# A change to a kernel

A Trainium2 kernel in raw Bass for eight cores. Each change is traced through the code before it is run; then its result is given, and at the end why.

## The inputs

From the reference program:

~~~python
D_MODEL = 1024
BATCH = 1
SEQ = 1024
DEPTH = 1
N_POOL_GROUPS = 4
POOL_WINDOWS = (2, 4, 8, 16)
D_POOL = D_MODEL // 2
POOL_GROUP_DIM = D_POOL // N_POOL_GROUPS
HEAD_DIM = 64
D_ATTN = D_MODEL - D_POOL
N_HEADS = D_ATTN // HEAD_DIM
D_MIX = D_POOL + D_ATTN
D_IN = D_POOL + 3 * D_ATTN
D_FF = ((8 * D_MODEL // 3 + 255) // 256) * 256
CONV_WIDTH = 3
Q_BLOCK = 128
N_MOD = 6
EPS = 1e-6
kernel_name = "hybrid_pool_stickbreaking_convffn_adaln"
_drawn_inputs = setup_inputs
def setup_inputs(seed: int = 0) -> dict:
    key = jax.random.key(seed)
    ks = jax.random.split(key, 20)
    f32 = jnp.float32
    n = lambda k, shape, s: jax.random.normal(k, shape, f32) * s
    return {
        "x": n(ks[0], (BATCH, SEQ, D_MODEL), 1.0),
        "c": n(ks[1], (BATCH, D_MODEL), 1.0),
        "ada_w": n(ks[2], (DEPTH, D_MODEL, N_MOD * D_MODEL), 0.5 * D_MODEL ** -0.5),
        "ada_b": n(ks[3], (DEPTH, N_MOD * D_MODEL), 0.02),
        "norm1_g": 1.0 + n(ks[4], (DEPTH, D_MODEL), 0.05),
        "w_in": n(ks[5], (DEPTH, D_MODEL, D_IN), D_MODEL ** -0.5),
        "pool_w": n(ks[6], (DEPTH, N_POOL_GROUPS, POOL_GROUP_DIM, POOL_GROUP_DIM), POOL_GROUP_DIM ** -0.5),
        "pool_b": n(ks[7], (DEPTH, N_POOL_GROUPS, POOL_GROUP_DIM), 0.02),
        "pool_scale": 1.0 + n(ks[8], (DEPTH, D_POOL), 0.1),
        "q_norm_g": 1.0 + n(ks[9], (DEPTH, HEAD_DIM), 0.05),
        "k_norm_g": 1.0 + n(ks[10], (DEPTH, HEAD_DIM), 0.05),
        "attn_out_g": 1.0 + n(ks[11], (DEPTH, N_HEADS, HEAD_DIM), 0.05),
        "w_out": n(ks[12], (DEPTH, D_MIX, D_MODEL), D_MIX ** -0.5),
        "norm2_g": 1.0 + n(ks[13], (DEPTH, D_MODEL), 0.05),
        "w_up": n(ks[14], (DEPTH, D_MODEL, 2 * D_FF), D_MODEL ** -0.5),
        "conv_w": n(ks[15], (DEPTH, CONV_WIDTH, 2 * D_FF), CONV_WIDTH ** -0.5),
        "conv_b": n(ks[16], (DEPTH, 2 * D_FF), 0.02),
        "w_down": n(ks[17], (DEPTH, D_FF, D_MODEL), D_FF ** -0.5),
    }
def setup_inputs(seed=0):
    import zlib
    import numpy as np
    out = dict(_drawn_inputs(seed))
    spreads = {}
    factors = {'norm1_g': 3.821,
     'pool_b': 8.0,
     'pool_scale': 3.098,
     'q_norm_g': 8.0,
     'k_norm_g': 8.0,
     'attn_out_g': 5.294,
     'norm2_g': 3.852,
     'conv_b': 8.0}
    for name, (base, spread) in spreads.items():
        noise = np.random.default_rng([zlib.crc32(name.encode()), seed]).standard_normal(out[name].shape)
        drawn = base * np.exp(spread * noise) if base else spread * noise
        out[name] = __import__('jax').numpy.asarray(drawn.astype(out[name].dtype))
    for name, factor in factors.items():
        out[name] = (out[name] * factor).astype(out[name].dtype)
    return out
~~~

## The kernel

This version passes the check below. Parts that the changes do not touch are left out, as marked.

~~~python
from contextlib import ExitStack
import numpy as np
import concourse.bass as bass
from concourse import mybir
F32 = mybir.dt.float32
F32R = mybir.dt.float32r
BF16 = mybir.dt.bfloat16
U32 = mybir.dt.uint32
ALU = mybir.AluOpType
ACT = mybir.ActivationFunctionType
AXIS = mybir.AxisListType
P = 128
CORES = 8
S = 1024
D = 1024
KT = D // P
DP = 512
GROUPS = 4
POOL_WINDOWS = (2, 4, 8, 16)
HEADS, HD = 8, 64
PAIRS = HEADS * HD // P
DFF = 2816
FT = DFF // P
NB = S // P
CONV_HALO = 2
HALO = 18
Q = P + CONV_HALO
OWN = P + HALO
QOFF = HALO - CONV_HALO
EPS = 1e-6
MASKED = -1e30
ABS_BITS = 0x7FFFFFFF
CH = 1024
HALF = 512
UNIT_HEADS = ((0, 3), (3, 6), (6, 8))
UNIT_COLS = tuple((a * Q, b * Q) for a, b in UNIT_HEADS)
NU = len(UNIT_HEADS)
SCALE1, SHIFT1, GATE1, SHIFT2, SCALE2, GATE2 = range(6)
ADA_ORDER = (1, 0, 2, 3, 4, 5)
QUARTERS, GATE2_STEPS = 4, 3
KEYS_FIRST, VALUES_FIRST = (1, 2, 3, 4, 0), 3
EARLY = len(KEYS_FIRST)
X_ORDER = (1, 2, 0, 3, 4, 5, 6, 7)
X_NTH = {b: n + 1 for n, b in enumerate(X_ORDER)}
K_NTH = {b: n + 1 for n, b in enumerate(KEYS_FIRST + (5, 6, 7))}
KBUFS = 5
XBUFS = 5
X_HOME = {**{b: (b, XBUFS + b) for b in range(EARLY)}, 5: (0, 1), 6: (2, 3), 7: (4, XBUFS + 4)}
FILL = [(kind, b, k) for kind, b in (("k", 5), ("v", 5), ("k", 6), ("v", 6), ("k", 7), ("v", 7)) for k in range(KT)]
FILL_TO = {1: (5, 10), 2: (15, 20), 3: (25, 30), 4: (34, 39), 5: (44, 48)}
POOL_IN = 1
DOWN_LAG = 2
SUMS_IN = ((16, 17), (18, 19, 20, 21), (22, 23, 24, 25), (26, 27, 28, 29), (30, 31, 32, 33), (34, 35, 36, 37), (38, 39), ())
OUT_FIRST = 3
KEY_ROWS_IN = ((2,), (3, 4), (5,), (6,), (), (7,), (), ())
VALUE_ROWS_IN = ((0, 1), (2, 3), (4,), (5,), (6,), (7,), (), ())
GATE2_IN = {6: 0, 9: 1, 12: 2, 15: 3}
FIRST = (("c", KT), ("ident", P))
PAR = (("expmask", NB), ("valid", 1), ("ada_b", 5 * KT), ("n1", KT), ("n2", KT), ("pool_b", GROUPS), ("pool_s", GROUPS),
       ("out_g", PAIRS), ("q_g", 1), ("k_g", 1), ("conv_w", 3 * 2 * FT), ("conv_b", 2 * FT))
TAB = (("headavg", P), ("keep", Q), ("invcnt", GROUPS * Q))
TAB2 = (("tri", P), ("mask0", Q), ("mask1", Q))
def columns_of(fields):
    cols, end = {}, 0
    for name, n in fields:
        cols[name] = slice(end, end + n)
        end += n
    return cols, end
FIRST_COL, FIRST_END = columns_of(FIRST)
PAR_COL, PAR_END = columns_of(PAR)
TAB_COL, TAB_END = columns_of(TAB)
# ... lines 72 to 81 left out
        s += [("ada", n) for n in SUMS_IN[b]]
    s += [("out", m) for m in range(OUT_FIRST)] + [("ada", n) for n in SUMS_IN[6]]
    s += [("out", m) for m in range(OUT_FIRST, KT)]
    for f in range(FT):
        s += [("gate", f), ("val", f), ("down", f)]
        if f % 2 and f < 2 * QUARTERS:
            s += [("gate2", f - 1), ("gate2", f)]
    return s
STREAM = weight_stream()
ROWS_IN = ("x", "xr")
RING0 = 5
RING1 = 16
def hybrid_layer(nc, w, cb, xb, xr, xo, first, par, tab, tab2, g2b, pw, out):
    with ExitStack() as ctx:
        base = (nc.sbuf_base + 31) // 32 * 32
        top = [base]
        def at(name, shape, dt, off):
            return nc.alloc_sbuf_tensor_at(name, shape, dt, offset=off)
        def take(nbytes):
            off = top[0]
            top[0] = (off + nbytes + 31) // 32 * 32
            assert top[0] <= 229368, top[0]
            return off
        def new(name, shape, dt=F32):
            n = 4 if dt != BF16 else 2
            for d in shape[1:]:
                n *= d
            return at(name, shape, dt, take(n))
        first_sb, par_sb, tab_sb = new("first", [P, FIRST_END]), new("params", [P, PAR_END]), new("tables", [P, TAB_END])
        ones = new("ones", [P, P])
        tri, negones = new("tri_r", [P, P], F32R), new("negones", [P, P], F32R)
        zeros_b, ident_b = new("zeros_b", [P, 512], BF16), new("ident_b", [P, P], BF16)
        mask_b = [new(f"mask_b{b}", [P, Q], BF16) for b in range(2)]
        c_act, c_row = new("c_act", [P, KT]), new("c_row", [P, D])
        mod_sum = new("mod_sum", [P, 5 * KT])
        modc = new("modc", [P, 5 * KT])
        gain = new("gain", [P, 2 * KT])
        qk_gain = new("qk_gain", [P, 1])
        x_own = new("x_own", [P, KT, OWN])
        ring = [new(f"ring{j}", [P, CH]) for j in range(RING0)]
        kv_at = take(4 * KT * HALF * 4)
        wk_hi, wk_lo, wv_hi, wv_lo = (at(name, [P, KT, HALF], F32R, kv_at + KT * HALF * 4 * j)
                                      for j, name in enumerate(("wk_hi", "wk_lo", "wv_hi", "wv_lo")))
        ring += [at(f"ring{RING0 + j}", [P, CH], F32, kv_at + 4 * CH * j) for j in range(RING1)]
        x_at = take(2 * XBUFS * KT * P * 4)
        x_buf = lambda name, j, shape, dt, off=0: at(name, shape, dt, x_at + 4 * KT * P * j + off)
        x_hi = [x_buf(f"x_hi{b}", X_HOME[b][0], [P, KT, P], F32R) for b in range(NB)]
        x_lo = [x_buf(f"x_lo{b}", X_HOME[b][1], [P, KT, P], F32R) for b in range(NB)]
        v_rows = [x_buf(f"v_rows{b}", XBUFS + b % 4, [P, HALF], F32, HALF * 4 * (b // 4)) for b in range(NB)]
        h_at = take(4 * KT * OWN)
        h_own, mix = at("h_own", [P, KT, OWN], F32, h_at), at("mix", [P, KT, Q], F32, h_at)
        sq = at("sq", [P, KT, OWN], F32, h_at)
        win_a = at("win_a", [P, GROUPS, OWN], F32, h_at)
        win_b = at("win_b", [P, GROUPS, OWN], F32, h_at + 4 * GROUPS * OWN)
        xss, rstd_x = new("xss", [P, NB]), new("rstd_x", [P, NB])
        shift_b = new("shift_b", [P, 2 * HALF])
        q_pad = new("q_pad", [P, HEADS, Q])
        k_at = take(KBUFS * HALF * 4)
        k_rows = [at(f"k_rows{j}", [P, HALF], F32, k_at + HALF * 4 * j) for j in range(KBUFS)]
        kn_at = take(2 * HALF * 4)
        kn = [at(f"kn{j}", [P, HALF], F32, kn_at + HALF * 4 * j) for j in range(2)]
        ksq = kn
        kT_at = take(2 * HALF * 4)
        kT = [at(f"kT{j}", [P, HALF], F32, kT_at + HALF * 4 * j) for j in range(2)]
        ksum, krstd = new("ksum", [P, HEADS]), new("krstd", [P, HEADS])
        shift_sum = [at("shift_sum_k", [P, HALF], F32, k_at), at("shift_sum_v", [P, HALF], F32, kT_at + HALF * 4)]
        rstd_own = at("rstd_own", [P, OWN], F32, kT_at + HALF * 4)
        tab2_sb = at("tables2", [P, TAB2_END], F32, kn_at + HALF * 4)
        u_cols = new("u_cols", [P, GROUPS, OWN])
        z_at = take(8 * HEADS * Q * 4)
        zbuf = lambda name, j, dt=F32: at(name, [P, HEADS * Q], dt, z_at + HEADS * Q * 4 * j)
        soft, loss, later, attn = zbuf("soft", 0), zbuf("loss", 1), zbuf("later", 2), zbuf("attn", 3)
        loss_hi, loss_lo = zbuf("loss_hi", 4, F32R), zbuf("loss_lo", 5, F32R)
        later_hi, later_lo = zbuf("later_hi", 6, F32R), zbuf("later_lo", 7, F32R)
        ring += [at(f"w_key{j}", [P, CH], F32, z_at + 4 * CH * j) for j in range(KT // 2)]
        ring += [at(f"w_query{j}", [P, CH], F32, z_at + 4 * CH * (KT // 2 + j)) for j in range(KT // 2)]
        qsq = at("qsq", [P, PAIRS * Q], F32, z_at)
        wpool, gate2_b = x_buf("wpool", 0, [P, GROUPS, P], F32), x_buf("gate2_b", 2, [P, D], F32)
        acc = [x_buf(f"gate2_acc{j}", 3, [P, 2, 256], F32, 2048 * j) for j in range(2)]
        osq = x_buf("osq", XBUFS + 4, [P, PAIRS * Q], F32)
        x2T, h2 = zbuf("x2T", 0), zbuf("h2", 1)
        sq2 = zbuf("sq2", 2)
        x2_rows = at("x2_rows", [P, D], F32, z_at + HEADS * Q * 4 * 3)
        out_rows = at("out_rows", [P, D], F32, z_at + HEADS * Q * 4 * 4)
        rstd2 = at("rstd2", [P, Q], F32, z_at + HEADS * Q * 4 * 5)
        wd_hi = [x_buf(f"wd_hi{n}", j, [P, D], F32R) for n, j in enumerate((0, 1, 4))]
        wd_lo = [x_buf(f"wd_lo{n}", XBUFS + j, [P, D], F32R) for n, j in enumerate((0, 1, 4))]
        ffn_at = z_at + HEADS * Q * 4 * 6
        ffn = lambda name, j, n=2, dt=F32: [at(f"{name}{i}", [P, P], dt, ffn_at + 4 * P * (j + i)) for i in range(n)]
        cgate, cval, silu, ff = ffn("cgate", 0), ffn("cval", 2), ffn("silu", 4), ffn("ff", 6)
        ff_hi, ff_lo = ffn("ff_hi", 8, 1 + DOWN_LAG, F32R), ffn("ff_lo", 9 + DOWN_LAG, 1 + DOWN_LAG, F32R)
        ps = ctx.enter_context(nc.psum_tensor("ps", [P, 8, 512], F32))
        KP, VP, KTB, Z0, O0 = 0, 1, 2, 3, 6
        def c_(name, a=0, b=None):
            t, sl = ((par_sb, PAR_COL[name]) if name in PAR_COL else (tab_sb, TAB_COL[name]) if name in TAB_COL else
                     (first_sb, FIRST_COL[name]))
            return t[:, sl.start + a:(sl.stop if b is None else sl.start + b)]
        def bc(ap, shape, axis):
            return ap.unsqueeze(axis).broadcast_to(shape)
        ident, headavg = c_("ident"), c_("headavg")
        def sem(name):
            return ctx.enter_context(nc.semaphore(name))
        s_cb, s_first = sem("c_rows_in"), sem("first_in")
        s_par, s_avg, s_tab, s_tab2 = sem("params_in"), sem("head_average_in"), sem("tables_in"), sem("copied_tables_in")
        s_xo, s_g2b, s_pw, s_out = (sem("x_own_in"), sem("gate2_bias_in"), sem("pool_weights_in"), sem("rows_stored"))
        s_ring = [sem(f"ring_in{j}") for j in range(len(ring))]
        s_fill, s_later0, s_setup = sem("fills_done"), sem("later_cleared"), sem("constants_ready")
        s_cact, s_crow = sem("c_act_ready"), sem("c_row_ready")
        s_adasum, s_g2sum = sem("modulation_summed"), sem("gate2_summed")
        s_gain, s_shift, s_mod, s_g2 = (sem("gain_ready"), sem("shift_ready"), sem("modulation_ready"),
                                        sem("gate2_piece_ready"))
        s_sq, s_ms, s_msread, s_rstd = (sem("own_squares_ready"), sem("own_mean_squares_ready"),
                                        sem("own_mean_squares_read"), sem("own_rstd_ready"))
        s_ownnorm, s_hown = sem("own_x_normed"), sem("h_own_ready")
        s_xhi, s_xlo = sem("x_hi_ready"), sem("x_split")
        s_xsq, s_rstdln, s_rstdx = sem("row_squares_summed"), sem("row_rstd_half"), sem("row_rstd_ready")
        s_wkhi, s_wklo, s_wvhi, s_wvlo = (sem("wk_hi_ready"), sem("wk_split"), sem("wv_hi_ready"), sem("wv_split"))
        s_shk, s_shv = sem("shift_products_k_summed"), sem("shift_products_v_summed")
        s_shps, s_shb = sem("shift_row_in_psum"), sem("shift_row_ready")
        s_qk, s_used = sem("q_products"), sem("u_weights_used")
        s_qsq, s_qms, s_qrstd, s_qpad, s_ucols = (sem("q_squared"), sem("q_mean_squares"), sem("q_rstd"), sem("q_ready"),
                                                  sem("u_ready"))
        s_k, s_v, s_kev, s_vev = sem("k_in_psum"), sem("v_in_psum"), sem("k_rows_ready"), sem("v_rows_ready")
        s_kraw, s_vraw = sem("k_raw_out_of_psum"), sem("v_raw_out_of_psum")
        s_ksq, s_ksum, s_krstd, s_kn = sem("k_squared"), sem("k_square_sums"), sem("k_rstd"), sem("k_normed")
        s_kturn, s_kT = sem("k_turned"), sem("kT_ready")
        s_z, s_abs, s_exp, s_ln, s_loss = (sem("scores_ready"), sem("abs_ready"), sem("exp_ready"), sem("softlog_ready"),
                                           sem("loss_ready"))
        s_losshi, s_losslo, s_laterhi, s_laterlo = (sem("loss_hi_ready"), sem("loss_lo_ready"), sem("later_hi_ready"),
                                                    sem("later_lo_ready"))
        s_later, s_e, s_attn, s_av = sem("later_ready"), sem("exponent_ready"), sem("attn_ready"), sem("attn_used")
        s_pool, s_pooled, s_y, s_mixp = (sem("pool_step"), sem("pooled_ready"), sem("pool_map_in_psum"),
                                         sem("pool_mix_ready"))
        s_osq, s_oms, s_orstd, s_mixo = sem("o_squared"), sem("o_mean_squares"), sem("o_rstd"), sem("o_mix_ready")
        s_proj, s_x2, s_sq2, s_ms2, s_rstd2, s_h2a, s_h2 = (
            sem("out_proj_in_psum"), sem("x2_ready"), sem("x2_squared"), sem("x2_mean_squares"), sem("x2_rstd"),
            sem("h2_scaled"), sem("h2_ready"))
        s_xturn, s_xrows = sem("x2_turned"), sem("x2_rows_ready")
        s_gate, s_val = sem("gate_in_psum"), sem("val_in_psum")
        s_cbase, s_ctap, s_conv = sem("conv_base_ready"), sem("conv_tap_added"), sem("conv_ready")
        s_silu, s_ff, s_ffhi, s_fflo = sem("silu_ready"), sem("ff_ready"), sem("ff_hi_ready"), sem("ff_lo_ready")
        s_wdhi, s_wdlo, s_down = sem("wd_hi_ready"), sem("wd_split"), sem("down_used")
        s_fin, s_rows = sem("ffn_gated"), [sem(f"out_quarter{j}_ready") for j in range(QUARTERS)]
        s_dchain = sem("vector_chain")
        slot_of, fill_of, prev_in = {}, {}, {}
        kv_end = STREAM.index(("out", OUT_FIRST))
        W_SLOT = RING0 + RING1
        fills, holder, n_ring = [0] * len(ring), {}, 0
        for n, chunk in enumerate(STREAM):
            if chunk[0] == "wk":
                j = W_SLOT + chunk[1]
            elif chunk[0] == "q":
                j = W_SLOT + KT // 2 + chunk[1]
            elif n < kv_end:
                j = n_ring % RING0
                n_ring += 1
            else:
                m = (n - kv_end) % (RING0 + RING1)
                j = RING0 + m if m < RING1 else (n_ring + m - RING1) % RING0
            slot_of[chunk], prev_in[chunk] = j, holder.get(j)
# ... lines 242 to 244 left out
        def arrived(chunk):
            return s_ring[slot_of[chunk]], fill_of[chunk]
# ... lines 247 to 256 left out
        def raw(chunk, k=None):
            t = ring[slot_of[chunk]]
            return t[:, :] if k is None else t[:, P * k:P * k + P]
        def half_of(kind, k):
            return raw((kind, k // 2))[:, HALF * (k % 2):HALF * (k % 2) + HALF]
        def flat(ap):
            return ap.rearrange("p a b -> p (a b)")
        def uc(g):
            return slice(*UNIT_COLS[g])
        def zps(g):
            a, b = UNIT_COLS[g]
            return ps[:, Z0 + g, 0:b - a]
        def k_ps(b):
            return ps[:, (Z0 + 2, VP, O0, O0 + 1, KP)[b] if b < EARLY else KP, :]
        def v_ps(b):
            return ps[:, (VP, O0, O0 + 1, KP)[b] if b < 4 else VP, :]
        def proj_ps(m):
            return ps[:, KP + m // 3, Q * (m % 3):Q * (m % 3) + Q]
        def y_ps(g):
            return ps[:, VP if g < 3 else KP, Q * (g % 3):Q * (g % 3) + Q]
        def quarter(j):
            return slice(256 * j, 256 * j + 256)
        def residual(engine, j):
            cols = quarter(j)
            return engine.tensor_tensor(out_rows[:, cols], out_rows[:, cols], x2_rows[:, cols], ALU.add)
        def x_cols(b):
            if b == 0:
                return x_own[:, :, HALO:], x_hi[0][:, :, :], x_lo[0][:, :, :]
            return raw(("x", b)), flat(x_hi[b][:, :, :]), flat(x_lo[b][:, :, :])
        def up_ps(f, half):
            return ps[:, Z0 + f % 3 if half == 0 else (KTB, O0, O0 + 1)[f % 3], 0:Q]
        gate2_tile = {j: f for f, j in GATE2_IN.items()}
        def gate2_ps(f):
            return ps[:, (KTB, O0, O0 + 1)[f % 3], 256:512]
# ... lines 291 to 331 left out
        def _(pool):
# ... lines 333 to 337 left out
            def chained(ins):
                ins.then_inc(s_pool, 1)
                steps[0] += 1
                pool.wait_ge(s_pool, steps[0])
            def pooling():
# ... lines 343 to 353 left out
                for win, g0 in ((a, 0), (b, 1)):
                    chained(g_.tensor_tensor(win[:, g0::2, QOFF:], win[:, g0::2, QOFF:], inv[:, g0::2, :], ALU.mult))
                    g_.tensor_tensor(u[:, g0::2, QOFF:], win[:, g0::2, QOFF:], u[:, g0::2, QOFF:],
                                     ALU.subtract).then_inc(s_pooled, 1)
            def gate2_sums(j):
                a, summed = acc[j % 2], GATE2_STEPS * j
# ... lines 360 to 379 left out
            for b in range(NB - 1):
                for g in range(NU):
                    pool.wait_ge(s_loss, NU * b + g + 1)
                    if b:
                        pool.wait_ge(s_laterlo, NU * (b - 1) + g + 1)
                    g_.tensor_tensor(later[:, uc(g)], later[:, uc(g)], loss[:, uc(g)], ALU.add).then_inc(s_later, 1)
                if b == POOL_IN:
                    pooling()
# ... lines 388 to 397 left out
        def _(act):
# ... lines 399 to 402 left out
            def wk_high(k):
                act.wait_ge(*arrived(("wk", k // 2)))
                act.wait_ge(s_gain, k + 1)
                a_.activation(wk_hi[:, k, :], half_of("wk", k), ACT.Identity, scale=gain[:, k:k + 1]).then_inc(s_wkhi, 1)
            def wv_high(k):
                act.wait_ge(*arrived(("wv", k // 2)))
                a_.activation(wv_hi[:, k, :], half_of("wv", k), ACT.Identity, scale=gain[:, k:k + 1]).then_inc(s_wvhi, 1)
            def x_high(b):
                if b == 0:
                    act.wait_ge(s_xo, 16)
                else:
                    act.wait_ge(*arrived(("x", b)))
                if b >= EARLY:
                    act.wait_ge(s_v, {5: 2, 6: 4, 7: 5}[b])
                src, hi, _ = x_cols(b)
                a_.activation(hi, src, ACT.Identity).then_inc(s_xhi, 1)
            def own_squares():
                a_.activation(sq[:, :, :], x_own[:, :, :], ACT.Square).then_inc(s_sq, 1)
            def own_rstd():
                act.wait_ge(s_ms, 1)
                a_.activation(rstd_own[:, :], ps[:, KTB, 0:OWN], ACT.Ln, bias=EPS, scale=1.0 / D).then_inc(s_msread, 1)
                act.wait_ge(s_msread, 1)
                a_.activation(rstd_own[:, :], rstd_own[:, :], ACT.Exp, scale=-0.5).then_inc(s_rstd, 1)
            def own_tile(k):
                act.wait_ge(s_ownnorm, 1)
                act.wait_ge(s_shift, k + 1)
                n = KT * SHIFT1 + k
                a_.activation(h_own[:, k, :], h_own[:, k, :], ACT.Identity, scale=gain[:, k:k + 1],
                              bias=modc[:, n:n + 1]).then_inc(s_hown, 1)
            def row_rstd(b):
                act.wait_ge(*arrived(("xr", b)))
                a_.activation(raw(("xr", b)), raw(("xr", b)), ACT.Square, accum_out=xss[:, b:b + 1]).then_inc(s_xsq, 1)
                act.wait_ge(s_xsq, b + 1)
                a_.activation(rstd_x[:, b:b + 1], xss[:, b:b + 1], ACT.Ln, bias=EPS, scale=1.0 / D).then_inc(s_rstdln, 1)
                act.wait_ge(s_rstdln, b + 1)
                a_.activation(rstd_x[:, b:b + 1], rstd_x[:, b:b + 1], ACT.Exp, scale=-0.5).then_inc(s_rstdx, 1)
            def shift_row(half):
                act.wait_ge(s_shps, half + 1)
                a_.activation(shift_b[:, HALF * half:HALF * half + HALF], ps[:, KTB, :], ACT.Identity).then_inc(s_shb, 1)
            def query_squares():
                act.wait_ge(s_qk, KT)
                for bank, n, lo in ((Z0, 3 * Q, 0), (Z0 + 1, Q, 3 * Q)):
                    a_.activation(qsq[:, lo:lo + n], ps[:, bank, 0:n], ACT.Square).then_inc(s_qsq, 1)
            def query_rstd():
                for j, (bank, n, lo) in enumerate(((Z0 + 2, 3 * Q, 0), (KTB, Q, 3 * Q))):
                    act.wait_ge(s_qms, j + 1)
                    a_.activation(qsq[:, lo:lo + n], ps[:, bank, 0:n], ACT.Ln, bias=EPS).then_inc(s_qrstd, 1)
                act.wait_ge(s_qrstd, 2)
                a_.activation(qsq[:, :], qsq[:, :], ACT.Exp, scale=-0.5).then_inc(s_qrstd, 1)
            def pooled_input(j, bank, a, b):
                act.wait_ge(s_used, (3, 4)[j])
                a_.activation(u_cols[:, a:b, :], ps[:, bank, 0:(b - a) * OWN].rearrange("p (g t) -> p g t", t=OWN),
                              ACT.Identity).then_inc(s_ucols, 1)
            def key_raw(b):
                act.wait_ge(s_k, K_NTH[b])
                a_.activation(k_rows[b][:, :], k_ps(b), ACT.Identity).then_inc(s_kraw, 1)
            def value_raw(b):
                act.wait_ge(s_v, b + 1)
                a_.activation(v_rows[b][:, :], v_ps(b), ACT.Identity).then_inc(s_vraw, 1)
            def key_squares(b):
                act.wait_ge(s_kev, b + 1)
                if b == 1:
                    act.wait_ge(s_setup, 6)
                if b >= 2:
                    act.wait_ge(s_kturn, b - 1)
                a_.activation(ksq[b % 2][:, :], k_rows[b % KBUFS][:, :], ACT.Square).then_inc(s_ksq, 1)
            def key_rstd(b):
                act.wait_ge(s_ksum, b + 1)
                if b:
                    act.wait_ge(s_kn, b)
                a_.activation(krstd[:, :], ksum[:, :], ACT.Ln, bias=EPS, scale=1.0 / HD).then_inc(s_krstd, 1)
                act.wait_ge(s_krstd, 2 * b + 1)
                a_.activation(krstd[:, :], krstd[:, :], ACT.Exp, scale=-0.5).then_inc(s_krstd, 1)
            def key_cols(b):
                act.wait_ge(s_kturn, b + 1)
                if b >= 2:
                    act.wait_ge(s_z, NU * (b - 1))
                a_.activation(kT[b % 2][:, :], ps[:, KTB, :], ACT.Identity).then_inc(s_kT, 1)
            def softlog(b):
                for g in range(NU + 1):
                    if g < NU:
                        act.wait_ge(s_abs, NU * b + g + 1)
                        a_.activation(soft[:, uc(g)], soft[:, uc(g)], ACT.Exp, scale=-1.0).then_inc(s_exp, 1)
                    if g:
                        act.wait_ge(s_exp, NU * b + g)
                        a_.activation(soft[:, uc(g - 1)], soft[:, uc(g - 1)], ACT.Ln, bias=1.0).then_inc(s_ln, 1)
            def loss_high(b):
                for g in range(NU):
                    act.wait_ge(s_loss, NU * b + g + 1)
                    if b:
                        act.wait_ge(s_e, NU * (b - 1) + g + 1)
                    a_.activation(loss_hi[:, uc(g)], loss[:, uc(g)], ACT.Identity).then_inc(s_losshi, 1)
            def weights(b):
                for g in range(NU):
                    act.wait_ge(s_e, NU * b + g + 1)
                    if b:
                        act.wait_ge(s_av, b)
                    a_.activation(attn[:, uc(g)], zps(g), ACT.Exp, bias=c_("expmask", b, b + 1)).then_inc(s_attn, 1)
            def later_high(b):
                for g in range(NU):
                    act.wait_ge(s_later, NU * b + g + 1)
                    act.wait_ge(s_e, NU * b + g + 1)
                    a_.activation(later_hi[:, uc(g)], later[:, uc(g)], ACT.Identity).then_inc(s_laterhi, 1)
            x_high(1)
            act.wait_ge(s_first, 16)
            a_.activation(c_act[:, :], c_("c"), ACT.Silu).then_inc(s_cact, 1)
            act.preload_act_table_set("natural_log_exp_and_others")
            wk_high(0)
            x_high(2)
            x_high(0)
            wk_high(1)
            x_high(3)
            wk_high(2)
            own_squares()
            x_high(4)
            for k in range(3, 6):
                wk_high(k)
            own_rstd()
            for k in range(6, KT):
                wk_high(k)
            wv_high(0)
            for b in KEYS_FIRST[:4]:
                key_raw(b)
            wv_high(1)
            own_tile(0)
            own_tile(1)
            for k in range(2, KT):
                wv_high(k)
                if k % 2:
                    own_tile(k - 1)
                    own_tile(k)
            row_rstd(0)
            query_squares()
            shift_row(0)
            value_raw(0)
            key_squares(0)
            row_rstd(1)
            key_rstd(0)
            query_rstd()
            key_cols(0)
            value_raw(1)
            value_raw(2)
            key_squares(1)
            key_rstd(1)
            for b in range(NB):
                softlog(b)
                loss_high(b)
                if b == 0:
                    shift_row(1)
                    value_raw(3)
                if b + 1 < NB:
                    key_cols(b + 1)
                if b < 3:
                    x_high(b + 5)
                weights(b)
                if b + 1 < NB:
                    later_high(b)
                if b == 0:
                    value_raw(4)
                    pooled_input(0, O0, 0, 3)
                    pooled_input(1, O0 + 1, 3, 4)
                if b < 3:
                    row_rstd(2 + 2 * b)
                    row_rstd(3 + 2 * b)
                if b + 2 < NB:
                    key_squares(b + 2)
                    key_rstd(b + 2)
            act.wait_ge(s_av, NB)
            for j in range(2):
                a_.activation(osq[:, 2 * Q * j:2 * Q * j + 2 * Q], ps[:, O0 + j, 0:2 * Q], ACT.Square).then_inc(s_osq, 1)
            for j in range(2):
                act.wait_ge(s_oms, j + 1)
                sl = osq[:, 2 * Q * j:2 * Q * j + 2 * Q]
                a_.activation(sl, ps[:, Z0 + j, 0:2 * Q], ACT.Ln, bias=EPS).then_inc(s_orstd, 1)
                act.wait_ge(s_orstd, 2 * j + 1)
                a_.activation(sl, sl, ACT.Exp, scale=-0.5).then_inc(s_orstd, 1)
            for m in range(KT):
# ... lines 580 to 586 left out
            for j in range(2):
                act.wait_ge(s_xturn, j + 1)
                a_.activation(x2_rows[:, 512 * j:512 * j + 512], ps[:, O0 + j, :], ACT.Identity).then_inc(s_xrows, 1)
            def conv_base(f, half, src, dst, ready):
                j = FT * half + f
                act.wait_ge(ready, f + 1)
                if f >= 2:
                    act.wait_ge(s_ff, f - 1)
                a_.activation(dst[f % 2][:, :], src[:, CONV_HALO:], ACT.Identity,
                              scale=c_("conv_w", 2 * 2 * FT + j, 2 * 2 * FT + j + 1),
                              bias=c_("conv_b", j, j + 1)).then_inc(s_cbase, 1)
            def ff_high(f):
                act.wait_ge(s_ff, f + 1)
                if f > DOWN_LAG:
                    act.wait_ge(s_down, f - DOWN_LAG)
                a_.activation(ff_hi[f % (DOWN_LAG + 1)][:, :], ff[f % 2][:, :], ACT.Identity).then_inc(s_ffhi, 1)
            for f in range(FT):
                conv_base(f, 0, up_ps(f, 0), cgate, s_gate)
# ... lines 605 to 607 left out
                if f > DOWN_LAG:
                    act.wait_ge(s_down, f - DOWN_LAG)
                a_.activation(wd_hi[f % (DOWN_LAG + 1)][:, :], raw(("down", f)), ACT.Identity).then_inc(s_wdhi, 1)
                act.wait_ge(s_conv, 2 * f + 1)
                a_.activation(silu[f % 2][:, :], cgate[f % 2][:, :], ACT.Silu).then_inc(s_silu, 1)
# ... lines 613 to 615 left out
        def _(dve):
            v_ = nc.vector
            links = [0]
            def chained(ins):
                ins.then_inc(s_dchain, 1)
                links[0] += 1
                dve.wait_ge(s_dchain, links[0])
            def add_bias(which):
                a = KT * which
                return v_.tensor_tensor(modc[:, a:a + KT], mod_sum[:, a:a + KT], c_("ada_b", a, a + KT), ALU.add)
            def ada_sum(n):
                dve.wait_ge(*arrived(("ada", n)))
                src = raw(("ada", n))
                v_.scalar_tensor_tensor(out=src, in0=src, scalar=1.0, in1=c_row[:, :], op0=ALU.mult, op1=ALU.mult,
                                        accum_out=mod_sum[:, n:n + 1]).then_inc(s_adasum, 1)
            def gain_of(k):
                dve.wait_ge(s_adasum, k + 1)
                v_.tensor_scalar(gain[:, k:k + 1], mod_sum[:, k:k + 1], modc[:, k:k + 1], c_("n1", k, k + 1), ALU.add,
                                 ALU.mult).then_inc(s_gain, 1)
            def shift_of(k):
                n = KT * SHIFT1 + k
                dve.wait_ge(s_adasum, n + 1)
                v_.tensor_scalar(modc[:, n:n + 1], mod_sum[:, n:n + 1], c_("ada_b", n, n + 1), None,
                                 ALU.add).then_inc(s_shift, 1)
            def wk_low(k):
                dve.wait_ge(s_wkhi, k + 1)
                v_.scalar_tensor_tensor(out=wk_lo[:, k, :], in0=half_of("wk", k), scalar=gain[:, k:k + 1],
                                        in1=wk_hi[:, k, :].bitcast(F32), op0=ALU.mult,
                                        op1=ALU.subtract).then_inc(s_wklo, 1)
            def wv_low(k):
                dve.wait_ge(s_wvhi, k + 1)
                v_.scalar_tensor_tensor(out=wv_lo[:, k, :], in0=half_of("wv", k), scalar=gain[:, k:k + 1],
                                        in1=wv_hi[:, k, :].bitcast(F32), op0=ALU.mult,
                                        op1=ALU.subtract).then_inc(s_wvlo, 1)
            def x_low(b):
                dve.wait_ge(s_xhi, X_NTH[b])
                src, hi, lo = x_cols(b)
                v_.tensor_tensor(lo, src, hi.bitcast(F32), ALU.subtract).then_inc(s_xlo, 1)
            def shift_product(kind, k):
                n = KT * SHIFT1 + k
# ... lines 656 to 664 left out
            def normed_rows(dst, src, b, cols):
                return v_.scalar_tensor_tensor(out=dst, in0=src, scalar=rstd_x[:, b:b + 1], in1=shift_b[:, cols],
                                               op0=ALU.mult, op1=ALU.add)
# ... lines 668 to 680 left out
            def value_rows(b):
                dve.wait_ge(s_rstdx, b + 1)
                dve.wait_ge(s_shb, 2)
                if b < 5:
                    dve.wait_ge(s_vraw, b + 1)
                    src = v_rows[b][:, :]
                else:
                    dve.wait_ge(s_v, b + 1)
                    src = v_ps(b)
                normed_rows(v_rows[b][:, :], src, b, slice(HALF, 2 * HALF)).then_inc(s_vev, 1)
            def key_sums(b):
                dve.wait_ge(s_ksq, b + 1)
                if b:
                    dve.wait_ge(s_krstd, 2 * b)
                v_.tensor_reduce(ksum[:, :], ksq[b % 2][:, :].rearrange("p (h d) -> p h d", d=HD), AXIS.X,
                                 ALU.add).then_inc(s_ksum, 1)
            def key_norm(b):
                dve.wait_ge(s_krstd, 2 * b + 2)
                v_.tensor_tensor(kn[b % 2][:, :].rearrange("p (h d) -> p h d", d=HD),
                                 k_rows[b % KBUFS][:, :].rearrange("p (h d) -> p h d", d=HD),
                                 bc(krstd[:, :], [P, HEADS, HD], 2), ALU.mult).then_inc(s_kn, 1)
            def magnitudes(b):
                for g in range(NU):
                    dve.wait_ge(s_z, NU * b + g + 1)
                    if b:
                        dve.wait_ge(s_loss, NU * (b - 1) + g + 1)
                    v_.tensor_scalar(soft[:, uc(g)].bitcast(U32), zps(g).bitcast(U32), ABS_BITS, None,
                                     ALU.bitwise_and).then_inc(s_abs, 1)
            def losses(b):
                for g in range(NU):
                    dve.wait_ge(s_ln, NU * b + g + 1)
                    if b:
                        dve.wait_ge(s_later, NU * (b - 1) + g + 1)
                    v_.scalar_tensor_tensor(out=loss[:, uc(g)], in0=zps(g), scalar=0.0, in1=soft[:, uc(g)],
                                            op0=ALU.max, op1=ALU.add).then_inc(s_loss, 1)
            def loss_low(b):
                for g in range(NU):
                    dve.wait_ge(s_losshi, NU * b + g + 1)
                    v_.tensor_tensor(loss_lo[:, uc(g)], loss[:, uc(g)], loss_hi[:, uc(g)].bitcast(F32),
                                     ALU.subtract).then_inc(s_losslo, 1)
            def later_low(b):
                for g in range(NU):
                    dve.wait_ge(s_laterhi, NU * b + g + 1)
                    v_.tensor_tensor(later_lo[:, uc(g)], later[:, uc(g)], later_hi[:, uc(g)].bitcast(F32),
                                     ALU.subtract).then_inc(s_laterlo, 1)
            def pool_maps():
                dve.wait_ge(s_y, 1)
                for g in range(GROUPS):
                    v_.tensor_scalar(mix[:, g, :], y_ps(g), c_("pool_b", g, g + 1), c_("pool_s", g, g + 1), ALU.add,
                                     ALU.mult).then_inc(s_mixp, 1)
            def gate2_quarter(j, f):
                cols = quarter(j)
                if j == 0:
                    dve.wait_ge(s_g2b, 16)
                v_.tensor_tensor(gate2_b[:, cols], gate2_ps(f), gate2_b[:, cols], ALU.add).then_inc(s_g2, 1)
            def padded_queries():
                dve.wait_ge(s_qrstd, 3)
                dve.wait_ge(s_setup, 1)
                dve.wait_ge(s_fill, 3)
                for bank, n, m in ((Z0, 3, 0), (Z0 + 1, 1, 3)):
                    for par in range(2):
                        rows = slice(HD * par, HD * par + HD)
                        v_.scalar_tensor_tensor(out=q_pad[rows, 2 * m + par:2 * (m + n):2, :],
                                                in0=ps[rows, bank, 0:n * Q].rearrange("p (m t) -> p m t", t=Q),
                                                scalar=qk_gain[rows, :],
                                                in1=qsq[rows, Q * m:Q * (m + n)].rearrange("p (m t) -> p m t", t=Q),
                                                op0=ALU.mult, op1=ALU.mult).then_inc(s_qpad, 1)
            def scale_step(k):
                ada_sum(k)
                gain_of(k)
                wk_low(k)
# ... lines 752 to 769 left out
            dve.wait_ge(s_fill, 2)
            v_.tensor_scalar(negones[:, :], ones[:, :], -1.0, None, ALU.mult).then_inc(s_setup, 1)
            dve.wait_ge(s_first, 16)
            v_.tensor_copy(ident_b[:, :], ident).then_inc(s_setup, 1)
            for j in range(KT // 2):
                for k in (2 * j, 2 * j + 1):
                    wv_low(k)
                for k in (2 * j, 2 * j + 1):
                    ada_sum(KT + k)
                    shift_of(k)
                    shift_product("wk", k)
                for k in (2 * j, 2 * j + 1):
                    shift_product("wv", k)
                if j == 2:
                    dve.wait_ge(s_tab2, 16)
                    for b in range(2):
                        v_.tensor_copy(mask_b[b][:, :], tab2_sb[:, TAB2_COL[f"mask{b}"]]).then_inc(s_setup, 1)
                    v_.tensor_copy(tri[:, :], tab2_sb[:, TAB2_COL["tri"]]).then_inc(s_setup, 1)
            key_rows(0)
            key_sums(0)
            key_rows(1)
            key_norm(0)
            padded_queries()
            key_sums(1)
            key_norm(1)
            for b in range(NB):
                magnitudes(b)
                if b == 6:
                    pool_maps()
                losses(b)
                loss_low(b)
                sums = SUMS_IN[b]
                if b != 3:
                    for n in KEY_ROWS_IN[b]:
                        key_rows(n)
                if b < 5:
                    value_rows(VALUE_ROWS_IN[b][0])
                if b < 3:
                    x_low(b + 5)
                for n in sums[:1]:
                    ada_sum(n)
                if b + 1 < NB:
                    later_low(b)
                if b < 2:
                    value_rows(VALUE_ROWS_IN[b][1])
                if b + 2 < NB:
                    key_sums(b + 2)
                for n in sums[1:-1]:
                    ada_sum(n)
                if b == 3:
                    key_rows(6)
                if b + 2 < NB:
                    key_norm(b + 2)
                for n in sums[1:][-1:]:
                    ada_sum(n)
                if b == 5:
                    value_rows(7)
            dve.wait_ge(s_adasum, 5 * KT)
            dve.wait_ge(s_osq, 1)
            for which in (GATE1, SHIFT2):
                add_bias(which).then_inc(s_mod, 1)
# ... lines 831 to 844 left out
            def shifted(k):
                sl = slice(Q * k, Q * k + Q)
                dve.wait_ge(s_h2a, k + 1)
                col = KT * SHIFT2 + k
                v_.scalar_tensor_tensor(out=h2[:, sl], in0=h2[:, sl], scalar=modc[:, col:col + 1], in1=c_("keep"),
                                        op0=ALU.add, op1=ALU.mult).then_inc(s_h2, 1)
# ... lines 851 to 872 left out
            def ff_low(f):
                dve.wait_ge(s_ffhi, f + 1)
                j = f % (DOWN_LAG + 1)
                if f > DOWN_LAG:
                    dve.wait_ge(s_down, f - DOWN_LAG)
                v_.tensor_tensor(ff_lo[j][:, :], ff[f % 2][:, :], ff_hi[j][:, :].bitcast(F32),
                                 ALU.subtract).then_inc(s_fflo, 1)
            for f in range(FT):
                taps(f, 0, cgate)
# ... lines 882 to 885 left out
                v_.tensor_tensor(wd_lo[j][:, :], raw(("down", f)), wd_hi[j][:, :].bitcast(F32),
                                 ALU.subtract).then_inc(s_wdlo, 1)
                taps(f, 1, cval)
                dve.wait_ge(s_silu, f + 1)
# ... lines 890 to 896 left out
            def gated(j):
                h, lo = divmod(256 * j, 512)
                dve.wait_ge(s_down, FT + h)
                v_.tensor_tensor(out_rows[:, quarter(j)], ps[:, KP + h, lo:lo + 256], gate2_b[:, quarter(j)],
                                 ALU.mult).then_inc(s_fin, 1)
# ... lines 902 to 910 left out
        def _(pe):
            t_ = nc.tensor
            def zero(bank, n):
                return t_.matmul(ps[:, bank, 0:n], zeros_b[:, 0:P], zeros_b[:, 0:n], start=True, stop=True)
            def add(dst, lhsT, rhs):
                return t_.matmul(dst, lhsT, rhs, start=False, stop=True, skip_group_check=True)
            def own_mean_squares():
                pe.wait_ge(s_fill, 2)
                pe.wait_ge(s_sq, 1)
                for k in range(KT):
                    mm = t_.matmul(ps[:, KTB, 0:OWN], ones[:, :], sq[:, k, :], start=(k == 0), stop=(k == KT - 1))
                mm.then_inc(s_ms, 1)
            def gate2_rows(j, f):
                pe.wait_ge(s_g2sum, GATE2_STEPS * (j + 1))
                return t_.matmul(gate2_ps(f), ones[:, :], acc[j % 2][:, 0, :], start=True, stop=True, skip_group_check=True)
            def column_tile(dst, chunk, moving):
                pe.wait_ge(*arrived(chunk))
                for k in range(KT):
                    mm = t_.matmul(dst, raw(chunk, k), moving(k), start=(k == 0), stop=(k == KT - 1))
                return mm
            def pooled_input(g):
                dst = ps[:, O0 + g // 3, OWN * (g % 3):OWN * (g % 3) + OWN]
                column_tile(dst, ("u", g), lambda k: h_own[:, k, :]).then_inc(s_used, 1)
            def products(b, k, dst, w_hi, w_lo):
                hi, lo = x_hi[b][:, k, :], x_lo[b][:, k, :]
                t_.matmul(dst, hi, w_hi[:, k, :], start=(k == 0), stop=False)
                t_.matmul(dst, hi, w_lo[:, k, :], start=False, stop=False)
                return t_.matmul(dst, lo, w_hi[:, k, :], start=False, stop=(k == KT - 1))
# ... lines 939 to 947 left out
            def values(b, k):
                pe.wait_ge(s_wvlo, k + 1)
                if k == 0:
                    pe.wait_ge(s_xlo, X_NTH[b])
                    pe.wait_ge(*((s_kraw, b + 1) if b < 4 else (s_vraw, 1) if b == 4 else (s_vraw, 5) if b == 5 else (s_vev, b)))
                mm = products(b, k, v_ps(b), wv_hi, wv_lo)
                if k == KT - 1:
                    mm.then_inc(s_v, 1)
            def fill(steps):
                for kind, b, k in steps:
                    (keys if kind == "k" else values)(b, k)
            def queries(k):
                pe.wait_ge(s_hown, k + 1)
                pe.wait_ge(*arrived(("q", k // 2)))
                for m in range(PAIRS):
                    mm = add(ps[:, Z0 + m // 3, Q * (m % 3):Q * (m % 3) + Q], half_of("q", k)[:, P * m:P * m + P],
                             h_own[:, k, QOFF:])
                mm.then_inc(s_qk, 1)
            def shift_row(half):
                pe.wait_ge(*((s_shk, s_shv)[half], KT))
                pe.wait_ge(*((s_msread, s_kT)[half], 1))
                t_.matmul(ps[:, KTB, :], ones[:, :], shift_sum[half][:, :], start=True, stop=True).then_inc(s_shps, 1)
            def query_means():
                pe.wait_ge(s_avg, 16)
                for j, (dst, n, lo) in enumerate(((Z0 + 2, 3 * Q, 0), (KTB, Q, 3 * Q))):
                    pe.wait_ge(s_qsq, j + 1)
                    pe.wait_ge(*((s_kev, 1) if j == 0 else (s_shb, 1)))
                    t_.matmul(ps[:, dst, 0:n], headavg, qsq[:, lo:lo + n], start=True, stop=True).then_inc(s_qms, 1)
            def turn_keys(b):
                pe.wait_ge(s_kn, b + 1)
                if b == 0:
                    pe.wait_ge(s_qrstd, 2)
                    pe.wait_ge(s_first, 16)
                elif b == 1:
                    pe.wait_ge(s_shb, 2)
                else:
                    pe.wait_ge(s_kT, b)
                for p in range(PAIRS):
                    mm = t_.transpose(ps[:, KTB, P * p:P * p + P], kn[b % 2][:, P * p:P * p + P], ident)
                mm.then_inc(s_kturn, 1)
            def scores(b):
                pe.wait_ge(s_kT, b + 1)
                for g, (h0, h1) in enumerate(UNIT_HEADS):
                    if b:
                        pe.wait_ge(s_attn, NU * (b - 1) + g + 1)
                    for h in range(h0, h1):
                        z = ps[:, Z0 + g, Q * (h - h0):Q * (h - h0) + Q]
                        keys_of = kT[b % 2][:, P * (h // 2):P * (h // 2) + P]
                        mm = t_.matmul(z, keys_of, q_pad[:, h, :], start=(h == h0), stop=True, skip_group_check=True)
                        if b < 2:
                            mm = add(z, ident_b[:, :], mask_b[b][:, :])
                    mm.then_inc(s_z, 1)
            def exponents(b):
                for g in range(NU):
                    pe.wait_ge(s_losshi, NU * b + g + 1)
                    add(zps(g), tri[:, :], loss_hi[:, uc(g)])
                    if b:
                        pe.wait_ge(s_laterlo, NU * (b - 1) + g + 1)
                        add(zps(g), negones[:, :], later_hi[:, uc(g)])
                        add(zps(g), negones[:, :], later_lo[:, uc(g)])
                for g in range(NU):
                    pe.wait_ge(s_losslo, NU * b + g + 1)
                    add(zps(g), tri[:, :], loss_lo[:, uc(g)]).then_inc(s_e, 1)
            def outputs(b):
                pe.wait_ge(s_vev, b + 1)
                pe.wait_ge(s_attn, NU * b + NU)
                for h in range(HEADS):
                    p, rows = h // 2, slice(HD * (h % 2), HD * (h % 2) + HD)
                    mm = add(ps[rows, O0 + p // 2, Q * (p % 2):Q * (p % 2) + Q], v_rows[b][:, HD * h:HD * h + HD],
                             attn[:, Q * h:Q * h + Q])
                mm.then_inc(s_av, 1)
            def project(m, es):
                if 0 in es:
                    pe.wait_ge(*arrived(("out", m)))
                for e in es:
                    mm = add(proj_ps(m), raw(("out", m), e), mix[:, e, :])
                return mm
            pe.wait_ge(s_fill, 1)
            zero(Z0, 3 * Q)
            zero(Z0 + 1, Q)
            for k in range(2):
                for b in (1, 2, 0):
                    keys(b, k)
            for k in range(2):
                keys(3, k)
            for b in (1, 2, 0, 3):
                keys(b, 2)
            for k in range(3):
                keys(4, k)
            own_mean_squares()
            for k in range(3, KT):
                for b in KEYS_FIRST:
                    keys(b, k)
# ... lines 1041 to 1161 left out
def tiles(a, k):
    return np.ascontiguousarray(a.reshape(k, P, -1).transpose(1, 0, 2))
def lay_out(i):
# ... lines 1165 to 1186 left out
    fill = {
        "tri": np.where(r >= r.T, -1.0, 0.0), "headavg": (r // HD == r.T // HD) / float(HD),
        "mask0": np.where(r + CONV_HALO >= t, MASKED, 0.0), "mask1": np.where(r >= P - CONV_HALO + t, MASKED, 0.0),
        "ada_b": np.concatenate([col(ada_b[v]) for v in ADA_ORDER[:5]], 1),
        "n1": col(i["norm1_g"]), "n2": col(i["norm2_g"]), "pool_b": col(i["pool_b"]), "pool_s": col(i["pool_scale"]),
        "out_g": col(i["attn_out_g"]), "q_g": np.tile(np.asarray(i["q_norm_g"])[0], 2)[:, None],
        "k_g": np.tile(np.asarray(i["k_norm_g"])[0], 2)[:, None], "conv_w": col(i["conv_w"]), "conv_b": col(i["conv_b"]),
# ... lines 1194 to 1216 left out
def build_program(nc):
    n_w = sum(c[0] not in ROWS_IN for c in STREAM)
    shapes = {"w": (n_w, P, CH), "cb": (P, D), "xb": (NB - 1, P, CH), "xr": (NB, P, D), "xo": (P, KT, OWN),
              "first": (P, FIRST_END), "par": (P, PAR_END), "tab": (P, TAB_END), "tab2": (P, TAB2_END), "g2b": (P, D), "pw": (P, GROUPS, P)}
    aps = [nc.dram_tensor(name, shape, F32, kind="ExternalInput").ap() for name, shape in shapes.items()]
    out = nc.dram_tensor("rows", (P, D), F32, kind="ExternalOutput").ap()
    hybrid_layer(nc, *aps, out)
# ... lines 1224 to 1238 left out
~~~

## The check

Each version is built for the chip and then run in the instruction-level simulator with its race detector on. The run must end, and the outputs must be finite and agree with the reference within bounds. A version can fail by a data race, a semaphore race, a deadlock, NaN or inf, wrong values, a read of memory that it has not written, or a refusal by the build. The simulator fills memory that was never written with NaN and refuses most reads of bytes that still belong to an earlier tile. The race detector takes semaphore waits and drains, with what follows from them, as order. Queue order serves between TensorE's matmuls and transposes, except in the row-tile case below; on another engine it does not order a compute instruction's write after an earlier compute instruction's read, whatever the distance. It also counts as data races, when nothing orders them, two engines on one PSUM bank and 32-partition quadrant, reads included; two matmuls from different row tiles of one tiling mode into one bank and quadrant; and two Pool instructions in which different Q7 cores both read or both write the same 16 partitions, the cores being counted from each operand's start partition. A wait on an engine's compute instruction covers its earlier compute instructions. Most reads of SBUF or PSUM bytes last written under another tensor's name are refused, padding included.

## Change 1, to the kernel above

~~~diff
--- before.py
+++ after.py
@@ -109,7 +109,7 @@
             return at(name, shape, dt, take(n))
         first_sb, par_sb, tab_sb = new("first", [P, FIRST_END]), new("params", [P, PAR_END]), new("tables", [P, TAB_END])
         ones = new("ones", [P, P])
-        tri, negones = new("tri_r", [P, P], F32R), new("negones", [P, P], F32R)
+        tri, negones = new("tri", [P, P]), new("negones", [P, P], F32R)
         zeros_b, ident_b = new("zeros_b", [P, 512], BF16), new("ident_b", [P, P], BF16)
         mask_b = [new(f"mask_b{b}", [P, Q], BF16) for b in range(2)]
         c_act, c_row = new("c_act", [P, KT]), new("c_row", [P, D])
@@ -151,7 +151,6 @@
         z_at = take(8 * HEADS * Q * 4)
         zbuf = lambda name, j, dt=F32: at(name, [P, HEADS * Q], dt, z_at + HEADS * Q * 4 * j)
         soft, loss, later, attn = zbuf("soft", 0), zbuf("loss", 1), zbuf("later", 2), zbuf("attn", 3)
-        loss_hi, loss_lo = zbuf("loss_hi", 4, F32R), zbuf("loss_lo", 5, F32R)
         later_hi, later_lo = zbuf("later_hi", 6, F32R), zbuf("later_lo", 7, F32R)
         ring += [at(f"w_key{j}", [P, CH], F32, z_at + 4 * CH * j) for j in range(KT // 2)]
         ring += [at(f"w_query{j}", [P, CH], F32, z_at + 4 * CH * (KT // 2 + j)) for j in range(KT // 2)]
@@ -207,8 +206,7 @@
         s_kturn, s_kT = sem("k_turned"), sem("kT_ready")
         s_z, s_abs, s_exp, s_ln, s_loss = (sem("scores_ready"), sem("abs_ready"), sem("exp_ready"), sem("softlog_ready"),
                                            sem("loss_ready"))
-        s_losshi, s_losslo, s_laterhi, s_laterlo = (sem("loss_hi_ready"), sem("loss_lo_ready"), sem("later_hi_ready"),
-                                                    sem("later_lo_ready"))
+        s_laterhi, s_laterlo = sem("later_hi_ready"), sem("later_lo_ready")
         s_later, s_e, s_attn, s_av = sem("later_ready"), sem("exponent_ready"), sem("attn_ready"), sem("attn_used")
         s_pool, s_pooled, s_y, s_mixp = (sem("pool_step"), sem("pooled_ready"), sem("pool_map_in_psum"),
                                          sem("pool_mix_ready"))
@@ -486,12 +484,6 @@
                     if g:
                         act.wait_ge(s_exp, NU * b + g)
                         a_.activation(soft[:, uc(g - 1)], soft[:, uc(g - 1)], ACT.Ln, bias=1.0).then_inc(s_ln, 1)
-            def loss_high(b):
-                for g in range(NU):
-                    act.wait_ge(s_loss, NU * b + g + 1)
-                    if b:
-                        act.wait_ge(s_e, NU * (b - 1) + g + 1)
-                    a_.activation(loss_hi[:, uc(g)], loss[:, uc(g)], ACT.Identity).then_inc(s_losshi, 1)
             def weights(b):
                 for g in range(NU):
                     act.wait_ge(s_e, NU * b + g + 1)
@@ -546,7 +538,6 @@
             key_rstd(1)
             for b in range(NB):
                 softlog(b)
-                loss_high(b)
                 if b == 0:
                     shift_row(1)
                     value_raw(3)
@@ -711,13 +702,9 @@
                     dve.wait_ge(s_ln, NU * b + g + 1)
                     if b:
                         dve.wait_ge(s_later, NU * (b - 1) + g + 1)
+                        dve.wait_ge(s_e, NU * (b - 1) + g + 1)
                     v_.scalar_tensor_tensor(out=loss[:, uc(g)], in0=zps(g), scalar=0.0, in1=soft[:, uc(g)],
                                             op0=ALU.max, op1=ALU.add).then_inc(s_loss, 1)
-            def loss_low(b):
-                for g in range(NU):
-                    dve.wait_ge(s_losshi, NU * b + g + 1)
-                    v_.tensor_tensor(loss_lo[:, uc(g)], loss[:, uc(g)], loss_hi[:, uc(g)].bitcast(F32),
-                                     ALU.subtract).then_inc(s_losslo, 1)
             def later_low(b):
                 for g in range(NU):
                     dve.wait_ge(s_laterhi, NU * b + g + 1)
@@ -797,7 +784,6 @@
                 if b == 6:
                     pool_maps()
                 losses(b)
-                loss_low(b)
                 sums = SUMS_IN[b]
                 if b != 3:
                     for n in KEY_ROWS_IN[b]:
@@ -999,15 +985,12 @@
                     mm.then_inc(s_z, 1)
             def exponents(b):
                 for g in range(NU):
-                    pe.wait_ge(s_losshi, NU * b + g + 1)
-                    add(zps(g), tri[:, :], loss_hi[:, uc(g)])
                     if b:
                         pe.wait_ge(s_laterlo, NU * (b - 1) + g + 1)
                         add(zps(g), negones[:, :], later_hi[:, uc(g)])
                         add(zps(g), negones[:, :], later_lo[:, uc(g)])
-                for g in range(NU):
-                    pe.wait_ge(s_losslo, NU * b + g + 1)
-                    add(zps(g), tri[:, :], loss_lo[:, uc(g)]).then_inc(s_e, 1)
+                    pe.wait_ge(s_loss, NU * b + g + 1)
+                    add(zps(g), tri[:, :], loss[:, uc(g)]).then_inc(s_e, 1)
             def outputs(b):
                 pe.wait_ge(s_vev, b + 1)
                 pe.wait_ge(s_attn, NU * b + NU)
~~~

### Trace

1. The diff, hunk by hunk.
- `tri` becomes an F32 `[P, P]` tensor named "tri"; `negones` stays F32R.
- `loss_hi` and `loss_lo` go (z slots 4 and 5).
- `s_losshi` and `s_losslo` go; `s_laterhi` and `s_laterlo` stay.
- `loss_high` goes from ACT, both the definition and the call after `softlog(b)`.
- `losses(b)` gains a wait on `s_e`, value 3(b-1)+g+1. `loss_low` and its call go from DVE.
- `exponents(b)` becomes one loop over g: the later products on banks Z0+g (3, 4, 5) come first, then the wait on `s_loss`, then one F32 product of `tri` and `loss`, which increments `s_e`.

2. Operands of the new matmul. `add(zps(g), tri[:, :], loss[:, uc(g)])` has both operands F32 in SBUF. Q is 130, so units 0 and 1 have 390 columns and unit 2 has 260, all within the 512 of one bank. The kernel already has F32 by F32 matmuls on these banks, in `scores`, with `kT` and `q_pad`. Dtype and shape are legal. The size of `tri` is unchanged at 512 bytes per partition, so space does not grow.

3. Who writes `tri` under its new name? `v_.tensor_copy(tri[:, :], tab2_sb[:, TAB2_COL["tri"]])` on DVE during j == 2 of setup. The first read follows `pe.wait_ge(s_loss, 1)`, and that increment comes from a later DVE instruction. A wait on an engine's compute instruction covers its earlier compute instructions, so the bytes are ready.

4. Slots 4 and 5 of z. `w_key` and `w_query` lie over the z area early on, and `out_rows` and `rstd2` take slots 4 and 5 late. Removing two tensors adds no reader. `loss` itself is still written by `losses` before PE reads it, through `s_loss`.

5. Is overwriting `loss` safe? At b=1, g=0 DVE waits `s_later` ≥ 1 (Pool has read `loss`) and `s_e` ≥ 1 (PE has read it through the new matmul). At b=7, g=2 the values are 21 and 21, and Pool's seven blocks times three give exactly 21. Both readers are covered.

6. Could the new `s_e` wait close a cycle? `losses(1)` needs `exponents(0)`, which needs `s_loss` 1 to 3 from `losses(0)`. `exponents(1)` needs `s_laterlo` 1 to 3; those need `later_high(0)`, which needs `s_later` and `s_e` 1 to 3. All come from block 0. In the middle, `losses(4)` needs `s_e` 13 to 15? With b=4 the expression NU*(b-1)+g+1 gives 10 to 12.

7. Correction to step 6: `losses(4)` waits 10 to 12, which is block 3, because block b supplies 3b+1 to 3b+3. The dependencies go backward in b only, so the printed parts show no cycle.

8. What ordered PE's writes to Z0+g against DVE's reads of them? For block b, DVE reads the bank twice: `magnitudes(b)` reads `zps(g).bitcast(U32)` after `s_z`, and `losses(b)` reads `in0=zps(g)` after `s_ln`. Before the change, the first PE write in `exponents` followed `pe.wait_ge(s_losshi, NU * b + g + 1)`. ACT made that increment after `s_loss` of the same b and g, so both DVE reads were over.

9. The same question after the change, at b=0. The `if b:` body is skipped, PE waits `s_loss` ≥ g+1, then adds. Both reads of bank Z0+g are finished, so block 0 is ordered.

10. Block b=1, g=0. PE waits only `s_laterlo` ≥ 1 and then issues `add(zps(g), negones[:, :], later_hi[:, uc(g)])` into bank 3, followed by `later_lo`. The wait on `s_loss` ≥ 4 stands after those two matmuls. Does `s_laterlo` ≥ 1 imply that `losses(1)` has read bank 3? DVE calls `later_low(b)` inside iteration b: `later_low(0)` runs in iteration 0, while `magnitudes(1)` and `losses(1)` run in iteration 1. The increment precedes the reads, so it orders nothing against them.

11. Could a wait outside `exponents` supply the order? The PE block loop is left out, so its calls are not seen. The printed helpers give these waits:
- `scores(1)` waits `s_kT` ≥ 2 and `s_attn` up to 3, all from before its own `s_z`.
- `turn_keys(2)` waits `s_kn` ≥ 3, from `key_norm(2)` in DVE iteration 0.
- `outputs(0)` waits `s_vev` ≥ 1 and `s_attn` ≥ 3.
- A fill of `values(5, k)` waits `s_xlo` and `s_vraw` ≥ 5; `value_raw(4)` is in ACT iteration 0, after `weights(0)`.

None reaches `losses(1)`. `keys` is partly left out, so its own wait is not settled here.

12. A later place inside the same loop. At b=1, g=1, PE has passed `s_loss` ≥ 4, which says only that unit 0 is done. `s_laterlo` ≥ 2 was met in DVE iteration 0. PE then adds into bank 4 while DVE's `losses(1)` for g=1 still waits `s_ln` ≥ 5 and afterwards reads bank 4. Likewise g=2 and bank 5.

13. Last block, b=7. PE waits `s_laterlo` ≥ 19 to 21, made by `later_low(6)` in iteration 6. `magnitudes(7)` and `losses(7)` come after it on DVE. No fills belong to block 7 in `FILL_TO`, whose keys end at 5. `scores(7)` waits `s_kT` ≥ 8 and `s_attn` ≤ 21, and `outputs(6)` waits `s_vev` ≥ 7 and `s_attn` ≥ 21; none of them covers `losses(7)`. The exposure recurs here.

14. Effect of the exposure. The PSUM page of the Trainium skill says TensorE writing and VectorE reading one bank and quadrant at once is a collision error with wrong data. Even without an overlap in the cycle, a read after the add sees the score minus `later`, so `max(z, 0)` and |z| would disagree and the values could change.

15. The rest. `weights(b)` reads `zps(g)` after `s_e` 3b+g+1, which now sits on the last PE write to that bank. `later_high(b)` waits the same value before it rewrites `later_hi`, and PE's reads of `later_hi` precede that increment. Both close.

16. Forecast. The later products write banks 3 to 5 with no wait covering DVE's reads of the same block's scores, first at b=1. The unordered pair should be reported before any output is compared, so wrong values rank second. The only reservations are a wait in the unseen PE loop and the one in `keys`, and no printed helper has one that would serve at b=1. A data race is expected.

Verdict before the run: it fails with a data race (chance of passing: 4 in 100).

### Result

The version failed with a data race.

~~~text
PsumBankConflict: PSUM bank conflict (core 0): PE WRITE(ps) and the earlier DVE READ(ps) both use PSUM bank 3, partitions 0-31, and nothing orders them: the earlier instruction is DVE instruction #105 and engine PE is only synchronized with DVE instructions through #103.
Prior Instruction I-1701 : DVE TensorScalarPtr wait:S[loss_ready]>=1 out=[dt.uint32@soft_140_set:[[1040, 128], [1, 390]]] in=[dt.uint32@ps_set+1536:[[4096, 128], [1, 390]], 2147483647] op0=AluOpType.bitwise_and reverse0=False op1=AluOpType.bypass reverse1=False apply_transpose=False is_tensor_scalar_addr=False is_scalar_tensor_tensor=False is_tensor_tensor_scan=False negate_second_output=False  update:S[abs_ready]++1
Current Instruction I-3000 :  PE Matmult wait:S[later_lo_ready]>=1 out=[dt.float32@ps_set+1536:[[4096, 128], [1, 390]]] in=[dt.float32r@later_hi_144_set:[[1040, 128], [1, 390]], dt.float32r@negones_54_set:[[128, 128], [1, 128]]] start_tensor_calc=False stop_tensor_calc=True tile_size=(128, 128) tile_position=(0, 0) 
~~~

## Trying a fix

Step 10 found it. PE I-3000, behind `later_lo_ready` ≥ 1, writes bank 3 with `later_hi` at b=1, g=0; DVE I-1701 (#105) is the bank read in `magnitudes(1)`, yet PE is ordered only through #103. `s_loss` must precede the later products in every unit.

~~~diff
--- before.py
+++ after.py
@@ -986,9 +986,9 @@
             def exponents(b):
                 for g in range(NU):
+                    pe.wait_ge(s_loss, NU * b + g + 1)
                     if b:
                         pe.wait_ge(s_laterlo, NU * (b - 1) + g + 1)
                         add(zps(g), negones[:, :], later_hi[:, uc(g)])
                         add(zps(g), negones[:, :], later_lo[:, uc(g)])
-                    pe.wait_ge(s_loss, NU * b + g + 1)
                     add(zps(g), tri[:, :], loss[:, uc(g)]).then_inc(s_e, 1)
             def outputs(b):
~~~

`s_loss` ≥ 3b+g+1 comes from the last DVE read of bank Z0+g in block b and covers the `magnitudes` read too, so all three banks close in every block. `losses(b)` waits only for `s_e` of block b-1, so the earlier wait makes no cycle. The F32 product reads all of `loss`. The remaining risk is an order that the removed ACT and DVE instructions gave to a left-out line. Chance of passing: 90 in 100.

The patched version passed the check.

The pass confirms that the moved wait orders the later products behind the DVE reads of the bank; the patched version was not run on a chip. It cures the fault and keeps the single F32 product and the removal of the `loss` split. It gives up only the later products' early start, which was the race. `losses(b)` "waits only for `s_e` of block b-1" is true of `s_e` alone: it also waits for `s_ln` and `s_later`.

## Why change 1 failed

The deciding rule, that two engines on one bank and quadrant need order, is in the check's text and on the Trainium skill's PSUM page. On a chip, overlapping accesses can end in the collision error and wrong read data; a read after the add would take altered scores. Before the change, the wait on `s_losshi` stood first, and `loss_high` had waited for `s_loss`.

The trace in hindsight. The forecast was right, and by the true cause. Step 10 decided it. Step 11 followed the read in `losses(1)`, while the message names an earlier one, in `magnitudes(1)`; both were unordered.

Step 6's "13 to 15?" was corrected on the spot to 10 to 12. Its "All come from block 0" holds for the waits that it lists, but the list for `exponents(1)` leaves out `pe.wait_ge(s_loss, NU * b + g + 1)`, which waits within the same block, for 4 to 6 at `b` = 1. That wait makes step 7's "The dependencies go backward in b only" false. There is still no cycle, since `losses(b)` needs `s_e` of the block before.

Steps 11 and 16 rested on the left-out PE loop and `keys`; the message settles that nothing there gave the order at `b` = 1. The `losses` exposure of steps 12 and 13 is gone in the patched version.

To carry over. When a change removes a handoff semaphore or reorders products accumulated into one PSUM bank, take the first write of the new order and check that the waits before it cover every other engine's earlier read or write of that bank and quadrant, in the same iteration or an earlier one, not only the readiness of its SBUF operand.
